# Reordered output projection, up-projection preamble and down-projection: earlier weight preparation, just-in-time row loads and read-ahead

A Trainium2 kernel in Tile, reviewed for correctness before it was run.

## The reference

~~~python
import math
import jax, jax.numpy as jnp
from jax import lax
import numpy as np
D_MODEL = 1024
BATCH = 1
SEQ = 1024
DEPTH = 1
DEC_BATCH = 1
DEC_SEQ = 32
PAST_LEN = 1024
CHUNK = 64
Q_BLOCK = 128
H_A = 8
D_NOPE = 64
D_ROPE = 32
D_VA = 64
D_CQ = 256
D_CKV = 256
ROPE_BASE = 10000.0
H_B = 4
D_HB = 64
W_B = H_B * 2 * D_HB
D_MIX = H_A * D_VA + W_B
D_IN = D_CQ + D_CKV + D_ROPE + 3 * W_B
D_FF = 2816
CONV_W = 3
D_PLE = 256
ALPHA = (2 * DEPTH) ** 0.25
BETA = (8 * DEPTH) ** -0.25
EPS = 1e-5
kernel_name = "hymba_mla_diffattn_convglu_stream_step"
def _rms(x, g):
    xf = x.astype(jnp.float32)
    y = xf * lax.rsqrt(jnp.mean(xf * xf, -1, keepdims=True) + EPS)
    return (y * g.astype(jnp.float32)).astype(x.dtype)
def _ln(x, g, b):
    xf = x.astype(jnp.float32)
    mu = jnp.mean(xf, -1, keepdims=True)
    var = jnp.mean(jnp.square(xf - mu), -1, keepdims=True)
    y = (xf - mu) * lax.rsqrt(var + EPS)
    return (y * g.astype(jnp.float32) + b.astype(jnp.float32)).astype(x.dtype)
def _rope(x, pos):
    half = D_ROPE // 2
    inv = 1.0 / (ROPE_BASE ** (jnp.arange(half, dtype=jnp.float32) / half))
    ang = pos.astype(jnp.float32)[:, None] * inv[None, :]
    shape = (1, pos.shape[0]) + (1,) * (x.ndim - 3) + (half,)
    cos = jnp.cos(ang).reshape(shape)
    sin = jnp.sin(ang).reshape(shape)
    xf = x.astype(jnp.float32)
    x1, x2 = xf[..., :half], xf[..., half:]
    return jnp.concatenate([x1 * cos - x2 * sin, x1 * sin + x2 * cos], -1).astype(x.dtype)
def _alibi_slopes(n):
    return np.array([2.0 ** (-8.0 * (h + 1) / n) for h in range(n)], dtype=np.float32)
def _attend(q, k, v, q_pos, k_pos, slopes, coef, scale):
    b, sq, h, m, dk = q.shape
    bs = Q_BLOCK if sq % Q_BLOCK == 0 else sq
    nb = sq // bs
    k_chunk = k_pos // CHUNK
    coef32 = coef.astype(jnp.float32)
    def block(args):
        qb, pb = args
        s = jnp.einsum('bqhmd,bkhmd->bhmqk', qb, k).astype(jnp.float32) * scale
        if slopes is not None:
            dist = jnp.abs(pb[:, None] - k_pos[None, :]).astype(jnp.float32)
            s = s - slopes[None, :, None, None, None] * dist
        allowed = k_chunk[None, :] <= (pb // CHUNK)[:, None]
        s = jnp.where(allowed, s, -jnp.inf)
        p = jax.nn.softmax(s, axis=-1)
        w = jnp.einsum('bhmqk,hm->bhqk', p, coef32).astype(v.dtype)
        return jnp.einsum('bhqk,bkhd->bqhd', w, v)
    qs = jnp.moveaxis(q.reshape(b, nb, bs, h, m, dk), 1, 0)
    ps = q_pos.reshape(nb, bs)
    o = lax.map(block, (qs, ps))
    return jnp.moveaxis(o, 0, 1).reshape(b, sq, h, v.shape[-1])
def _token_mixers(x, pos, past, lp, layer_idx):
    b, s, _ = x.shape
    proj = x @ lp['w_in']
    o1 = D_CQ
    o2 = o1 + D_CKV
    o3 = o2 + D_ROPE
    o4 = o3 + W_B
    o5 = o4 + W_B
    c_q = _rms(proj[..., :o1], lp['g_cq'])
    c_kv = _rms(proj[..., o1:o2], lp['g_ckv'])
    k_r = _rope(proj[..., o2:o3], pos)
    dq = proj[..., o3:o4].reshape(b, s, H_B, 2, D_HB)
    dk = proj[..., o4:o5].reshape(b, s, H_B, 2, D_HB)
    dv = proj[..., o5:].reshape(b, s, H_B, 2 * D_HB)
    q = (c_q @ lp['w_uq']).reshape(b, s, H_A, D_NOPE + D_ROPE)
    q = jnp.concatenate([q[..., :D_NOPE], _rope(q[..., D_NOPE:], pos)], -1)
    if past is None:
        k_pos = pos
        c_all, kr_all, dk_all, dv_all = c_kv, k_r, dk, dv
    else:
        p_ckv, p_kr, p_dk, p_dv = past
        k_pos = jnp.arange(p_ckv.shape[1] + s)
        c_all = jnp.concatenate([p_ckv, c_kv], 1)
        kr_all = jnp.concatenate([p_kr, k_r], 1)
        dk_all = jnp.concatenate([p_dk, dk], 1)
        dv_all = jnp.concatenate([p_dv, dv], 1)
    sk = c_all.shape[1]
    k_nope = (c_all @ lp['w_uk']).reshape(b, sk, H_A, D_NOPE)
    v_a = (c_all @ lp['w_uv']).reshape(b, sk, H_A, D_VA)
    k_a = jnp.concatenate([k_nope, jnp.broadcast_to(kr_all[:, :, None, :], (b, sk, H_A, D_ROPE))], -1)
    o_a = _attend(q[:, :, :, None, :], k_a[:, :, :, None, :], v_a, pos, k_pos, None,
                  jnp.ones((H_A, 1), jnp.float32), (D_NOPE + D_ROPE) ** -0.5)
    lam_init = 0.8 - 0.6 * math.exp(-0.3 * layer_idx)
    f32 = jnp.float32
    lam = (jnp.exp(jnp.sum(lp['lambda_q1'].astype(f32) * lp['lambda_k1'].astype(f32)))
           - jnp.exp(jnp.sum(lp['lambda_q2'].astype(f32) * lp['lambda_k2'].astype(f32))) + lam_init)
    coef = jnp.broadcast_to(jnp.stack([jnp.ones_like(lam), -lam]), (H_B, 2))
    slopes = jnp.asarray(_alibi_slopes(H_B))
    o_b = _attend(dq, dk_all, dv_all, pos, k_pos, slopes, coef, D_HB ** -0.5)
    o_b = _rms(o_b, lp['g_subln']) * (1.0 - lam_init)
    mix = jnp.concatenate([o_a.reshape(b, s, H_A * D_VA), o_b.reshape(b, s, W_B)], -1)
    return mix @ lp['w_o'], (c_kv, k_r, dk, dv)
def _conv_ffn(h, conv_state, lp):
    b, s, _ = h.shape
    u = h @ lp['w_up']
    if conv_state is None:
        conv_state = jnp.zeros((b, CONV_W - 1, 2 * D_FF), u.dtype)
    up = jnp.concatenate([conv_state, u], 1)
    z = lp['conv_b'] + sum(up[:, j:j + s] * lp['conv_w'][j] for j in range(CONV_W))
    g, v = z[..., :D_FF], z[..., D_FF:]
    out = (jax.nn.gelu(g, approximate=False) * v) @ lp['w_down']
    return out, up[:, -(CONV_W - 1):]
def _layer(x, p_emb, pos, past, conv_state, lp, layer_idx):
    a, rows = _token_mixers(x, pos, past, lp, layer_idx)
    h = _ln(ALPHA * x + a, lp['ln1_g'], lp['ln1_b'])
    f, new_conv = _conv_ffn(h, conv_state, lp)
    h = _ln(ALPHA * h + f, lp['ln2_g'], lp['ln2_b'])
    gate = jax.nn.sigmoid(h @ lp['w_ple_gate'] + lp['b_ple_gate'])
    y = h + gate * (p_emb @ lp['w_ple_proj'])
    return y, rows + (new_conv,)
def setup_inputs(seed: int = 0) -> dict:
    key = jax.random.key(seed)
    ks = iter(jax.random.split(key, 48))
    def nrm(shape, scale=1.0):
        return jax.random.normal(next(ks), shape, jnp.float32) * scale
    L = DEPTH
    w_in = jnp.concatenate([nrm((L, D_MODEL, D_CQ + D_CKV + D_ROPE + 2 * W_B), D_MODEL ** -0.5),
                            nrm((L, D_MODEL, W_B), BETA * D_MODEL ** -0.5)], -1)
    return {
        'x_prompt': nrm((BATCH, SEQ, D_MODEL)),
        'x_sample': nrm((DEC_BATCH, DEC_SEQ, D_MODEL)),
        'cache_ckv': nrm((L, DEC_BATCH, PAST_LEN, D_CKV)),
        'cache_krope': nrm((L, DEC_BATCH, PAST_LEN, D_ROPE)),
        'cache_diff_k': nrm((L, DEC_BATCH, PAST_LEN, H_B, 2, D_HB)),
        'cache_diff_v': nrm((L, DEC_BATCH, PAST_LEN, H_B, 2 * D_HB), BETA),
        'state_ffn_conv': nrm((L, DEC_BATCH, CONV_W - 1, 2 * D_FF)),
        'p_prompt': nrm((L, BATCH, SEQ, D_PLE)),
        'p_sample': nrm((L, DEC_BATCH, DEC_SEQ, D_PLE)),
        'w_in': w_in,
        'g_cq': 1.0 + nrm((L, D_CQ), 0.01),
        'w_uq': nrm((L, D_CQ, H_A * (D_NOPE + D_ROPE)), D_CQ ** -0.5),
        'g_ckv': 1.0 + nrm((L, D_CKV), 0.01),
        'w_uk': nrm((L, D_CKV, H_A * D_NOPE), D_CKV ** -0.5),
        'w_uv': nrm((L, D_CKV, H_A * D_VA), BETA * D_CKV ** -0.5),
        'lambda_q1': nrm((L, D_HB), 0.1),
        'lambda_k1': nrm((L, D_HB), 0.1),
        'lambda_q2': nrm((L, D_HB), 0.1),
        'lambda_k2': nrm((L, D_HB), 0.1),
        'g_subln': 1.0 + nrm((L, 2 * D_HB), 0.01),
        'w_o': nrm((L, D_MIX, D_MODEL), BETA * D_MIX ** -0.5),
        'ln1_g': 1.0 + nrm((L, D_MODEL), 0.01),
        'ln1_b': nrm((L, D_MODEL), 0.01),
        'w_up': nrm((L, D_MODEL, 2 * D_FF), D_MODEL ** -0.5),
        'conv_w': nrm((L, CONV_W, 2 * D_FF), CONV_W ** -0.5),
        'conv_b': nrm((L, 2 * D_FF), 0.01),
        'w_down': nrm((L, D_FF, D_MODEL), BETA * D_FF ** -0.5),
        'ln2_g': 1.0 + nrm((L, D_MODEL), 0.01),
        'ln2_b': nrm((L, D_MODEL), 0.01),
        'w_ple_gate': nrm((L, D_MODEL, D_MODEL), D_MODEL ** -0.5),
        'b_ple_gate': nrm((L, D_MODEL), 0.01),
        'w_ple_proj': nrm((L, D_PLE, D_MODEL), D_PLE ** -0.5),
    }
def reference(x_prompt, x_sample, cache_ckv, cache_krope, cache_diff_k, cache_diff_v, state_ffn_conv,
              p_prompt, p_sample, w_in, g_cq, w_uq, g_ckv, w_uk, w_uv, lambda_q1, lambda_k1,
              lambda_q2, lambda_k2, g_subln, w_o, ln1_g, ln1_b, w_up, conv_w, conv_b, w_down,
              ln2_g, ln2_b, w_ple_gate, b_ple_gate, w_ple_proj):
    past_len = cache_ckv.shape[2]
    pos_p = jnp.arange(x_prompt.shape[1])
    pos_s = past_len + jnp.arange(x_sample.shape[1])
    y_p, y_s = x_prompt, x_sample
    new_p, new_s = [], []
    for i in range(DEPTH):
        lp = {'w_in': w_in[i], 'g_cq': g_cq[i], 'w_uq': w_uq[i], 'g_ckv': g_ckv[i], 'w_uk': w_uk[i],
              'w_uv': w_uv[i], 'lambda_q1': lambda_q1[i], 'lambda_k1': lambda_k1[i],
              'lambda_q2': lambda_q2[i], 'lambda_k2': lambda_k2[i], 'g_subln': g_subln[i],
              'w_o': w_o[i], 'ln1_g': ln1_g[i], 'ln1_b': ln1_b[i], 'w_up': w_up[i],
              'conv_w': conv_w[i], 'conv_b': conv_b[i], 'w_down': w_down[i], 'ln2_g': ln2_g[i],
              'ln2_b': ln2_b[i], 'w_ple_gate': w_ple_gate[i], 'b_ple_gate': b_ple_gate[i],
              'w_ple_proj': w_ple_proj[i]}
        y_p, st_p = _layer(y_p, p_prompt[i], pos_p, None, None, lp, i)
        past = (cache_ckv[i], cache_krope[i], cache_diff_k[i], cache_diff_v[i])
        y_s, st_s = _layer(y_s, p_sample[i], pos_s, past, state_ffn_conv[i], lp, i)
        new_p.append(st_p)
        new_s.append(st_s)
    sp = [jnp.stack([st[j] for st in new_p]) for j in range(5)]
    ss = [jnp.stack([st[j] for st in new_s]) for j in range(5)]
    return (y_p, y_s, sp[0], sp[1], sp[2], sp[3], sp[4], ss[0], ss[1], ss[2], ss[3], ss[4])
_first_inputs = setup_inputs
def setup_inputs(seed=0):
    import zlib
    import numpy as np
    out = dict(_first_inputs(seed))
    spreads = {}
    factors = {'cache_ckv': 5.967,
     'cache_krope': 8.0,
     'g_cq': 8.0,
     'w_uq': 3.209,
     'g_ckv': 5.363,
     'w_uk': 3.465,
     'w_uv': 2.687,
     'g_subln': 8.0,
     'ln1_g': 5.529,
     'ln1_b': 5.722,
     'conv_b': 8.0,
     'ln2_g': 6.089,
     'ln2_b': 6.502,
     'b_ple_gate': 8.0}
    for name, (base, spread) in spreads.items():
        noise = np.random.default_rng([zlib.crc32(name.encode()), seed]).standard_normal(out[name].shape)
        drawn = base * np.exp(spread * noise) if base else spread * noise
        out[name] = __import__('jax').numpy.asarray(drawn.astype(out[name].dtype))
    for name, factor in factors.items():
        out[name] = (out[name] * factor).astype(out[name].dtype)
    return out
_narrow_inputs = setup_inputs
def setup_inputs(seed=0):
    out = dict(_narrow_inputs(seed))
    wider = {'g_subln': 8.48,
     'ln1_g': 4.74,
     'ln1_b': 4.64,
     'conv_b': 3.52,
     'ln2_g': 6.15,
     'ln2_b': 6.17,
     'b_ple_gate': 12.0}
    for name, times in wider.items():
        mean = out[name].mean()
        out[name] = (mean + times * (out[name] - mean)).astype(out[name].dtype)
    return out
_drawn_inputs = setup_inputs
def setup_inputs(seed=0):
    import zlib
    import numpy as np
    out = dict(_drawn_inputs(seed))
    spreads = {}
    factors = {'b_ple_gate': 3.719}
    for name, (base, spread) in spreads.items():
        noise = np.random.default_rng([zlib.crc32(name.encode()), seed]).standard_normal(out[name].shape)
        drawn = base * np.exp(spread * noise) if base else spread * noise
        out[name] = __import__('jax').numpy.asarray(drawn.astype(out[name].dtype))
    for name, factor in factors.items():
        out[name] = (out[name] * factor).astype(out[name].dtype)
    return out
~~~

## The kernel before

This version passed the check below.

Parts that the change does not touch are left out, as marked.

~~~python
import math
from contextlib import ExitStack
import concourse.bass as bass
import concourse.tile as tile
from concourse import mybir
from concourse._compat import with_exitstack
F32 = mybir.dt.float32
F32R = mybir.dt.float32r
AF = mybir.ActivationFunctionType
ALU = mybir.AluOpType
AX = mybir.AxisListType
D = 1024
SEQ = 1024
DEC = 32
H_A = 8
H_B = 4
D_FF = 2816
NF = D_FF // 128
ALPHA = 2.0 ** 0.25
EPS = 1e-5
LAM_INIT = 0.8 - 0.6 * math.exp(-0.3 * 0)
SCALE_A = 96.0 ** -0.5
SCALE_B = 64.0 ** -0.5
BIG = 3.0e38
T = 1058
S0 = 1026
NB = ((0, 354), (354, 352), (706, 352))
TOK = [(t * 128, 128) for t in range(8)] + [(S0, DEC)]
@with_exitstack
def layer(ctx: ExitStack, tc: tile.TileContext, a, o):
    nc = tc.nc
    PE, ACT, DVE, POOL, SP = nc.tensor, nc.scalar, nc.vector, nc.gpsimd, nc.sync
    cpool = ctx.enter_context(tc.tile_pool(name="cpool", bufs=1))
    HP = ctx.enter_context(tc.tile_pool(name="HP", bufs=22))
    SL = ctx.enter_context(tc.tile_pool(name="SL", bufs=4))
    ST = ctx.enter_context(tc.tile_pool(name="ST", bufs=2))
    SM = ctx.enter_context(tc.tile_pool(name="SM", bufs=4))
    PM = ctx.enter_context(tc.tile_pool(name="PM", bufs=4, space=bass.MemoryType.PSUM))
    PD = ctx.enter_context(tc.tile_pool(name="PD", bufs=2, space=bass.MemoryType.PSUM))
    DR = ctx.enter_context(tc.tile_pool(name="DR", bufs=1, space=bass.MemoryType.DRAM))
    uid = [0]
    def nm(s):
        uid[0] += 1
        return f"{s}{uid[0]}"
    def pair(shape=(128, 2, T), dt=F32R):
        return HP.tile(list(shape), dt, tag="h", name=nm("h"))
    def gpair(dt=F32):
        return [pair((128, 2, T), dt) for _ in range(2)]
    def slab(shape=(128, T), dt=F32):
        return SL.tile(list(shape), dt, tag="s", name=nm("s"))
    def stg(shape=(128, T), dt=F32):
        return ST.tile(list(shape), dt, tag="t", name=nm("t"))
    def pm(shape=(128, 512)):
        return PM.tile(list(shape), F32, tag="m", name=nm("pm"))
    def pd(shape=(128, 1024)):
        return PD.tile(list(shape), F32, tag="d", name=nm("pd"))
    def small(n, dt=F32, tag=None, bufs=None):
        return SM.tile([128, n], dt, tag=tag or f"sm{n}", name=nm("sm"), bufs=bufs)
    def f(ap):
        return ap.bitcast(F32)
    def sub(eng, out, x, y):
        return eng.tensor_tensor(out, x, y, ALU.subtract)
    def split(hi, lo, src, eng=None, pace=False):
        c = ACT.copy(hi, src)
        if pace:
# ... lines 66 to 69 left out
    def behind(ins, g):
        if g is not None:
            tc.add_manual_dep(
# ... lines 73 to 80 left out
    def paced(ins):
        return behind(ins, mark[0])
    def load(dst, src):
        return held(SP.dma_start(dst, src))
    def zero(ap):
        return held(POOL.memset(ap, 0.0))
    def scale(eng, out, x, s):
        return eng.tensor_scalar(out, x, s, 0.0, ALU.mult, ALU.add)
    def stage(srcs):
# ... lines 90 to 95 left out
        return st
    def parts(st, n, eng=None):
        w = pair()
        split(w[:, 0, :n], w[:, 1, :n], st[:, :n], eng)
        return w
    def wload(srcs, n, eng=None):
        return parts(stage(srcs), n, eng)
    def three(ps, pairs):
# ... lines 104 to 122 left out
    ident = cpool.tile([128, 128], F32, name="ident")
    SP.dma_start(ident, a["c_id"])
    neghalf = cpool.tile([128, 1], F32, name="neghalf")
    POOL.memset(neghalf, -0.5)
    def rstd(out, var, n, scale):
        v = small(n)
        w = v[: out.shape[0], :n]
# ... lines 130 to 218 left out
    rows_s = cpool.tile([DEC, 1024], F32, name="rows_s", tag="x4")
# ... lines 220 to 248 left out
    kr = cpool.tile([128, 9, 32], F32, name="kr")
# ... lines 250 to 261 left out
    lam = cpool.tile([128, 1], F32, name="lam")
# ... lines 263 to 266 left out
    ls = cpool.tile([128, 4], F32, name="ls")
# ... lines 268 to 273 left out
    g8 = cpool.tile([128, 128], F32, name="g8")
# ... lines 275 to 285 left out
    col = cpool.tile([128, 4], F32, name="col")
    load(col, a["c_col"])
    coef = cpool.tile([128, 1], F32, name="coef")
    DVE.tensor_scalar(coef, lam, col[:, 3:4], col[:, 2:3], ALU.mult, ALU.add)
    V = {}
    def sb_init():
# ... lines 292 to 301 left out
        V["ptl"] = cpool.tile([DEC, 128], F32, name="ptl", tag="ptl")
# ... lines 303 to 374 left out
    def prep_b(h):
        def bias():
            bm[h] = slab()
            if h == 0:
                load(bm[0][:, :1024], a["c_dist"])
            paced(scale(POOL, bm[h][:, :1024], bm[max(h - 1, 0)][:, :1024], 0.25 if h else -2.0))
        def keys(m):
# ... lines 382 to 384 left out
            K, Q = V["k"][:, m], pair()
# ... lines 386 to 415 left out
    sb_sum()
    def softmax_rows(ps, bias, n, sc, out, mx):
        DVE.tensor_tensor_reduce(out, ps, bias, -sc, BIG, ALU.add, ALU.min, mx)
    def chunks(n):
# ... lines 420 to 483 left out
    SWAP = [(i + 16) % 32 for i in range(32)]
    L = {"vt": {}, "qrp": {}}
    def latent_in(t):
# ... lines 487 to 493 left out
        for i, d in enumerate((L["cq"], L["ck"])):
            split(d[0][:, :, c0 : c0 + n], d[1][:, :, c0 : c0 + n], ps[:, 2 * i : 2 * i + 2, :n])
        if t == 8:
            for d in L["cq"] + L["ck"]:
# ... lines 498 to 512 left out
    def values(hf, t):
# ... lines 514 to 521 left out
        for e in range(2):
            split(d[:, :, e, 64 * e : 64 * e + 64], d[:, :, e, 64 - 64 * e : 128 - 64 * e], v[:, :, e])
    def keys_init():
        L["QK"] = QK = [[pair() for _ in range(2)] for _ in range(2)]
        L["krs"] = krs = cpool.tile([128, DEC], F32R, name="krs")
# ... lines 527 to 529 left out
        for e in range(2):
            split(QK[e][1][64:96, 0, :1024], QK[e][1][64:96, 1, :1024], kps[:32, :1024])
        kps = pm()
        PE.transpose(kps[:32, :DEC], kr[:DEC, 8], ident[:DEC, :DEC])
# ... lines 534 to 537 left out
        L["qsn"] = cpool.tile([128, 4, 64], F32, name="qs_nope", tag="y1")
        POOL.memset(L["qsn"], 0.0)
        L["qsr"] = cpool.tile([128, 2, 128], F32R, name="qs_rope", tag="y2")
    def mask_in():
        L["mask"] = SM.tile([128, 1024], mybir.dt.bfloat16, tag="sam", name="mask", bufs=1)
        st = stg()
        load(st[:, :1024], a["c_mask"])
        POOL.tensor_copy(L["mask"], st[:, :1024])
    def rotary(hf):
        def table(c0, n):
            L["tab"] = stg()
            load(L["tab"][:, : 2 * n].rearrange("p (a c) -> p a c", a=2), a["c_rq"].rearrange("a p c -> p a c")[:, :, c0 : c0 + n])
        def first(c0, n):
            wrv, cq, tab = L["wrv"], L["cq"], L["tab"]
# ... lines 552 to 557 left out
            ACT.copy(y, ps[:, :n])
            DVE.tensor_tensor(x, ps[:, :n], tab[:, :n], ALU.mult)
            DVE.stream_shuffle(y, y, SWAP)
            POOL.tensor_tensor(y, y, tab[:, n : 2 * n], ALU.mult)
        def second(c0, n):
            qrp = L["qrp"][hf]
            x, y = L["rot"]
            POOL.tensor_tensor(x, x, y, ALU.add)
            split(qrp[:, 0, c0 : c0 + n], qrp[:, 1, c0 : c0 + n], x, POOL)
            if c0 + n < T:
                return
            for j in range(4):
                r = slice(32 * j, 32 * j + 32)
                for part, rows in ((0, 0), (1, 32), (0, 64)):
                    ACT.copy(L["qsr"][rows : rows + 32, hf, 32 * j : 32 * j + 32], f(qrp[r, part, S0:T]))
        return [
            lambda: table(*NB[0]),
# ... lines 575 to 579 left out
    KB = ((0, 512), (512, 512))
    def prep_a(pr, park):
        hf, pp = pr // 2, pr % 2
        QK, j = L["QK"], 2 * pp
        def block(which, c0, n):
            if which == 0 and c0 == 0:
                qrp = L["qrp"][hf]
                if park:
                    L["park"] = slab()
                SP.dma_start(f(QK[0][0][64:96]), f(qrp[32 * j : 32 * j + 32]))
                if not park:
                    SP.dma_start(f(QK[1][0][64:96]), f(qrp[32 * j + 32 : 32 * j + 64]))
            cT = L["ck"] if which else L["cq"]
            ww = L["wqk"][:, :, 512 * which :]
# ... lines 594 to 597 left out
            cs = slice(c0, c0 + n)
            split(QK[0][which][0:64, 0, cs], QK[0][which][0:64, 1, cs], ps[0:64, :n])
            if park:
                ACT.copy(L["park"][64 * which : 64 * which + 64, cs], ps[64:128, :n])
            else:
                split(QK[1][which][0:64, 0, cs], QK[1][which][0:64, 1, cs], ps[64:128, :n])
            if c0 + n == T:
                for e in range(2):
# ... lines 606 to 608 left out
    def unpark(pr):
        hf, j = pr // 2, 2 * (pr % 2) + 1
        d, src = L["QK"][1], L["park"]
        SP.dma_start(f(d[0][64:96]), f(L["qrp"][hf][32 * j : 32 * j + 32]))
        for which in range(2):
            s = src[64 * which : 64 * which + 64, :1024]
            h, l = d[which][0:64, 0, :1024], d[which][0:64, 1, :1024]
            scale(POOL, h, s, 1.0)
            if which:
                DVE.tensor_tensor(l, s, f(h), ALU.subtract)
            else:
                sub(POOL, l, s, f(h))
    class UnitA:
# ... lines 622 to 624 left out
        def front(self):
# ... lines 626 to 628 left out
            Q, K = qk[0][:96], qk[1][:96]
            self.p = p = slab() if i % 4 or h in (2, 7) else stg()
            st = small(4, tag="ast", bufs=4)
            ps = pd()
            for c, w in chunks(n):
                three(ps[:, c : c + w], [(Q[:, 0, i * 128 : (i + 1) * 128], Q[:, 1, i * 128 : (i + 1) * 128],
                                          K[:, 0, c : c + w], K[:, 1, c : c + w])])
            softmax_rows(ps[:, :n], L["mask"][:, 896 - 128 * i : 1024], n, SCALE_A, p[:, :n], st[:, 0:1])
            ACT.activation(p[:, :n], p[:, :n], AF.Exp, bias=st[:, 0:1], scale=-1.0, accum_out=st[:, 1:2])
            DVE.reciprocal(st[:, 2:3], st[:, 1:2])
            UnitA.last = mark[0] = scale(POOL, p[:, :n], p[:, :n], st[:, 2:3])
        def back(self):
            h, i, p = self.h, self.i, self.p
# ... lines 642 to 650 left out
            for k0 in range(0, i + 1, 4):
# ... lines 652 to 655 left out
                d = pts[k0 // 4]
                UnitA.turned = split(d[:, 0, :kn, 128 * ib : 128 * ib + 128], d[:, 1, :kn, 128 * ib : 128 * ib + 128], pt[:, :kn])
            if ib:
                POOL.memset(f(pts[-1][:, :, (kt - 1) % 4, 0:128]), 0.0)
                return
            c = 256 * (j % 2)
            for k in range(kt):
                for hl in range(2):
                    PE.matmul(po[:, c : c + 256], vt[k // 4][:, k % 4, h % 4], pts[k // 4][:, hl, k % 4],
                              start=(k == 0 and hl == 0), stop=(k == kt - 1 and hl == 1))
            if j % 2 == 0:
                e = h % 2
                own, oth = slice(64 * e, 64 * e + 64), slice(64 - 64 * e, 128 - 64 * e)
                d = hd(L["mixA"], h // 2)[own, 256 * j : 256 * j + 512]
                ACT.copy(d, po[oth])
                DVE.tensor_tensor(d, po[own], d, ALU.add)
    def sa_query():
        x = pair((128, 2, T), F32)
        L["wukT"] = wukT = x[:, 0, :1024].rearrange("p (a b) -> p a b", a=4)
        st = stg()
        load(st[:, :1024].rearrange("p (k c) -> p k c", k=2), w_uk)
        for k in range(2):
            ps = pm((128, 4, 128))
# ... lines 679 to 682 left out
        for k in range(2):
            ps = pm()
            for pr in range(4):
                PE.matmul(ps[:, pr * 64 : pr * 64 + 64], wukT[:, pr, k * 128 : (k + 1) * 128], L["qsn"][:, pr], start=True, stop=True)
            split(qab[:, k, 0], qab[:, k, 1], ps[:, :256])
    def sa_load():
        L["cth"] = gpair(F32R)
        L["call"], L["pta"] = (pair((128, 8, 256), F32) for _ in range(2))
        load(L["call"], a["cache_ckv"].rearrange("(k p) c -> p k c", p=128))
    def sa_keys(k):
        cth, call = L["cth"], L["call"]
        for q in range(2):
            ps = pm()
            for j in range(4):
                PE.transpose(ps[:, j * 128 : (j + 1) * 128], call[:, 4 * q + j, k * 128 : (k + 1) * 128], ident)
            split(cth[0][:, k, 512 * q : 512 * q + 512], cth[1][:, k, 512 * q : 512 * q + 512], ps)
        for p in range(2):
            ACT.copy(cth[p][:, k, 1024:1056], f(L["ck"][p][:, k, S0:T]))
    def sa_rotary():
        crs = stg()[:, :256].rearrange("p (k c) -> p k c", k=8)
        load(crs, a["cache_kr"].rearrange("(k p) c -> p k c", p=128))
        krc = L["krc"] = pair()[:, 0]
        kps = pd()
# ... lines 706 to 711 left out
        L["ptal"] = cpool.tile([DEC, 256], F32, name="ptal", tag="ptl")
    def sa_scores(g):
        sb = L["sb", g] = slab()
        st = small(8, tag="bst", bufs=4)
        gs = slice(128 * g, 128 * g + 128)
        qab, cth, krc = L["qab"], L["cth"], L["krc"]
# ... lines 718 to 726 left out
        DVE.reduce_max(st[:, 0:1], sb[:, :1056], AX.X)
        DVE.tensor_scalar(st[:, 1:2], st[:, 0:1], -SCALE_A, None, ALU.mult)
        ACT.activation(sb[:, :1056], sb[:, :1056], AF.Exp, bias=st[:, 1:2], scale=SCALE_A, accum_out=st[:, 2:3])
        DVE.reciprocal(st[:, 3:4], st[:, 2:3])
        scale(POOL, sb[:, :1056], sb[:, :1056], st[:, 3:4])
    def sa_turn(g):
        sb = L["sb", g]
# ... lines 734 to 750 left out
    def sa_end():
        wv = stg()
        load(wv[:, :1024].rearrange("p (k c) -> p k c", k=2), w_uv)
        ola = L["ola"]
        ps = pm()
# ... lines 756 to 763 left out
    w_o = a["w_o"].rearrange("(k p) c -> p k c", p=128)
    wb = []
    def wo_block(c, N):
        per = 1024 // N
        return [wload([(0, 1024, w_o[:, (4 + i * per) % 8 : (4 + i * per) % 8 + per, c : c + N])], 1024) for i in range(8 // per)]
    units = [UnitB(h, i) for h in range(4) for i in range(7, -1, -1)]
    units += [UnitA(h, i) for h in range(8) for i in range(7, -1, -1)]
    def open_gate():
        gate[0] = UnitB.last
    hook(4, sb_end)
    for h in range(3):
        for k, st in enumerate(prep_b(h + 1)):
            hook(8 * h + 1 + k, st)
    for t in range(9):
# ... lines 778 to 781 left out
    hook(27, keys_init)
    for k, st in enumerate(rotary(0)):
        hook(26 + k, st)
    hook(30, mask_in, lambda: [st() for st in prep_a(0, False)])
    for t in range(8):
        hook(31, lambda t=t: values(0, t))
    for pr in range(1, 4):
        base = 32 + 16 * pr
        if pr == 2:
# ... lines 791 to 794 left out
            for t in range(8):
                hook(base - 11 + t // 2, lambda t=t: values(1, t))
            for k, st in enumerate(rotary(1)):
                hook(base - 12 + k, st)
        hook(base - 5, lambda pr=pr: [st() for st in prep_a(pr, True)])
        hook(base + 3, lambda pr=pr: unpark(pr))
    for n, s in enumerate((sa_load, sa_query, lambda: sa_keys(0), lambda: sa_keys(1), sa_rotary, lambda: sa_scores(0),
                           lambda: sa_scores(1), lambda: sa_turn(0), lambda: sa_turn(1), lambda: sa_values(0), lambda: sa_values(1), sa_end)):
        hook(84 + n, s)
    hook(94, lambda: gate.__setitem__(0, UnitA.last), lambda: wb.append(wo_block(0, 256)))
    waiting = []
    for n in range(len(units)):
# ... lines 807 to 809 left out
        units[n].front()
        waiting.append(units[n])
        while len(waiting) > (2 if n < 8 or n >= 32 else 3):
            waiting.pop(0).back()
    for n, u in enumerate(waiting):
        for s in hooks.get(len(units) + n, ()):
            s()
        u.back()
    mixA = L["mixA"]
    gate[0], mark[0] = UnitA.last, UnitA.turned
    acc = [pair((128, 2, 1024), F32) for _ in range(4)]
    acc_s = cpool.tile([DEC, 1024], F32, name="acc_s", tag="x4")
    order = (8, 7, 6, 5, 4, 3, 2, 1, 0)
    def arow(t):
        return acc[t // 2][:, t % 2] if t < 8 else acc_s
    mixp = {}
    msam = small(512, F32R, tag="sam", bufs=1).rearrange("p (k h c) -> p k h c", k=8, h=2)
    def mix_in(t):
        c0, n = TOK[t]
        d = mixp[t] = pair((128, 8, 2, 128)) if t < 8 else msam
        for i in range(4):
            src = (mixB if i < 2 else mixA)[i % 2][:, :, c0 : c0 + n]
            split(d[:, 2 * i : 2 * i + 2, 0, :n], d[:, 2 * i : 2 * i + 2, 1, :n], src, pace=t < 7)
    mix_in(8)
    def proj_rows(t, wk, N):
        n = TOK[t][1]
        ps = pm()
        d = mixp[t]
        if t < 8:
            three(ps[:, :N], [(d[:, k, 0], d[:, k, 1], *wk(k)) for k in range(8)])
            return ps[:, :N], None
        sample_rows(ps, lambda k: d[:, k].rearrange("p h c -> p (h c)"), wk, 8, N)
        return ps[:DEC, :N], ps[DEC : 2 * DEC, :N]
    def wo_at(ws, N):
        per = 1024 // N
        return lambda k: tuple(ws[k // per][:, hl, (k % per) * N : (k % per + 1) * N] for hl in (0, 1))
    def residual(t, c, N, ps, ps2):
        n = TOK[t][1]
        d = arow(t)[:n, c : c + N]
        mark[0] = DVE.scalar_tensor_tensor(d, d, ALPHA, ps, ALU.mult, ALU.add)
        if ps2 is not None:
            lo = small(512, tag="srow", bufs=2)
            ACT.copy(lo[:n, :N], ps2)
            DVE.tensor_tensor(d, d, lo[:n, :N], ALU.add)
    def unit(r, n):
        bs = small(12, tag="bn")
        mv = small(4, tag="mv")
        for i in range(2):
            DVE.bn_stats(bs[:n, 6 * i : 6 * i + 6], r[:, 512 * i : 512 * i + 512])
        DVE.bn_aggr(mv[:n, 0:2], bs[:n].rearrange("p (a b) -> p a b", a=2))
        rstd(mv[:n, 2:3], mv[:n, 1:2], 1, 1.0)
        DVE.tensor_scalar(r, r, mv[:n, 0:1], mv[:n, 2:3], ALU.subtract, ALU.mult)
    def norm(r, n, g, b, eng=None):
        unit(r, n)
        (eng or POOL).tensor_tensor(r, r, g[:n, :D], ALU.mult)
        (eng or POOL).tensor_tensor(r, r, b[:n, :D], ALU.add)
    for t in order:
        load(arow(t)[: TOK[t][1]], a["x_p"][t * 128 : (t + 1) * 128, :] if t < 8 else a["x_s"])
    wb.append(wo_block(256, 256))
    mix_in(order[1])
    for i in range(2):
        wb.append(wo_block(256 * (i + 2), 256))
        for m, t in enumerate(order):
            if i == 0 and 1 < m + 1 < 9:
                mix_in(order[m + 1])
            ps, ps2 = proj_rows(t, wo_at(wb[i], 256), 256)
            residual(t, 256 * i, 256, ps, ps2)
    hrow = [DR.tile([128, 1024], F32, name=nm("hrow")) for _ in range(8)]
    def h_rows(t):
        for i in (2, 3):
            ps, ps2 = proj_rows(t, wo_at(wb[i], 256), 256)
            residual(t, 256 * i, 256, ps, ps2)
        unit(arow(t)[: TOK[t][1]], TOK[t][1])
        if t < 8:
            SP.dma_start(hrow[t], arow(t))
    BW = 264
    NP = 7
    hC = {}
    def combos(b11, b12, b21, b22, t4, dst):
        t1, t2, t3, t4 = t4
        sub(DVE, t1, b12, b11)
        sub(DVE, t2, b22, t1)
        sub(DVE, t3, b22, b12)
        sub(DVE, t4, b21, t2)
        for i, src in enumerate((b11, b21, t2, t3, t1, t4, b22)):
            split(*dst(i), src)
    def hc_tiles(b):
        for i in range(NP):
            if (b, i) not in hC:
                hC[b, i] = pair((128, 4, 2, BW))
    def h_turn(t, d):
        n = TOK[t][1]
        ps = pd((128, 8, 128))
        for j in range(8):
            PE.transpose(ps[:, j, :n], arow(t)[:n, j * 128 : (j + 1) * 128], ident[:n, :n])
        for j in range(8):
            ACT.activation(d[:, j], ps[:, j, :n], AF.Identity, bias=lnT[:, 8 + j : 9 + j], scale=lnT[:, j : j + 1])
    def h_pair(b, q):
        t = 4 * (1 - b) + 2 * q
        hh = pair((128, 2, 8, 128), F32)
        for e in range(2):
            h_turn(t + e, hh[:, e])
        hc_tiles(b)
        tt = pair((128, 4, 4, 128), F32)
        cs = slice(128 * q, 128 * q + 128)
        combos(hh[:, 0, 0:4], hh[:, 1, 0:4], hh[:, 0, 4:8], hh[:, 1, 4:8], [tt[:, j] for j in range(4)],
               lambda i: (hC[b, i][:, :, 0, cs], hC[b, i][:, :, 1, cs]))
    def h_sample(b):
        ps = V["hs"]
        hc_tiles(b)
        tt = V["hs2"][:, 128 * b : 128 * b + 128].rearrange("p (j k c) -> p j k c", j=4, k=4)
        q = [ps[:, 4 * kh : 4 * kh + 4, 16 * b + 8 * h : 16 * b + 8 * h + 8] for kh in range(2) for h in range(2)]
        combos(*q, [tt[:, j] for j in range(4)], lambda i: (hC[b, i][:, :, 0, 256:BW], hC[b, i][:, :, 1, 256:BW]))
    NM = 2 * NF
    cp = cpool.tile([128, 6, NM], F32, name="cp", tag="y1")
    cst = stg()
    craw = cst[:NM, :768].rearrange("p (j c) -> p j c", j=6)
    SP.dma_start(craw[:, 0:3], a["conv_w"].rearrange("j (m p) -> m j p", p=128))
    SP.dma_start(craw[:, 3], a["conv_b"].rearrange("o (m p) -> m (o p)", p=128))
    SP.dma_start(craw[:, 4:6], a["state"].rearrange("j (m p) -> m j p", p=128))
    ps = pm()
    for j in range(6):
        PE.transpose(ps[:, j * NM : (j + 1) * NM], craw[:, j], ident[:NM, :NM])
    ACT.copy(cp.rearrange("p j m -> p (j m)"), ps[:, : 6 * NM])
    lnT = cpool.tile([128, 16], F32, name="lnT")
    for j, key in enumerate(("ln1_g", "ln1_b")):
        SP.dma_start(cst[8 * j : 8 * j + 8, 768:896], a[key].rearrange("o (m p) -> m (o p)", p=128))
    ps = pm()
    PE.transpose(ps[:, :16], cst[:16, 768:896], ident[:16, :16])
    ACT.copy(lnT, ps[:, :16])
    ucol = cpool.tile([128, 4, NM], F32, name="ucol", tag="y2")
    w_up = a["w_up"].rearrange("(k p) c -> p k c", p=128)
    w_dn = a["w_down"].rearrange("(k p) c -> p k c", p=128)
    def up_load(m):
        R = pair((128, 8, 2, 128), F32)
        for j in range(2):
            load(R[:, :, j], w_up[:, :, (m + j * NF) * 128 : (m + j * NF + 1) * 128])
        return R
    class UpWeights:
# ... lines 949 to 952 left out
        def part(self, i):
            if i == 1:
                S = pair((128, 4, 4, 128), F32)
                self.s = s1, s2, s3, s4 = [S[:, j] for j in range(4)]
                DVE.tensor_tensor(s1, self.a21, self.a22, ALU.add)
                sub(DVE, s2, s1, self.a11)
            if i == 2:
# ... lines 960 to 963 left out
            if i == 5:
                self.last = pair((128, 2, 2, 4, 128))
            w = self.last[:, i - 5] if i >= 5 else (stg if i == 4 else slab)((128, 2, 4, 128), F32R)
            split(w[:, 0], w[:, 1], src)
            self.w[i] = w
    class UpPair:
# ... lines 970 to 974 left out
        def at(self, j, b, h):
# ... lines 976 to 978 left out
            return v[:, 2 * (1 - b) : 2 * (1 - b) + 2, h], u[:, s : s + 8]
        def read(self, ps, j, b, h, add):
            d, ds = self.at(j, b, h)
            v, vs = ps[:, :256].rearrange("p (x c) -> p x c", c=128), ps[:, 256:BW]
            for x, y in ((d, v), (ds, vs)):
                if add:
                    UnitF[0] = DVE.tensor_tensor(x, y, x, ALU.add)
                else:
                    ACT.copy(x, y)
        def product(self, w, i, b):
            if i == 0 and (0, b) not in self.ps:
                x = pd()
                self.ps[0, 0], self.ps[0, 1] = self.ps.get((0, 0), x), x[:, 512:]
            if i in (1, 3):
                self.ps[i, b] = pm()
            ps = self.ps[0 if i % 2 == 0 else 3 if i == 5 else i, b]
            first = i in (0, 1, 3)
            for k in range(4):
                c = hC[b, i]
                PE.matmul(ps[:, :BW], w[:, 0, k], c[:, k, 0], start=first and k == 0, stop=False, skip_group_check=True)
                PE.matmul(ps[:, :BW], w[:, 0, k], c[:, k, 1], start=False, stop=False, skip_group_check=True)
                PE.matmul(ps[:, :BW], w[:, 1, k], c[:, k, 0], start=False, stop=k == 3, skip_group_check=True)
            j, h, add = ((0, 0, False), (0, 0, True), (1, 0, False), (1, 1, False), (1, 1, True), (1, 0, True), (0, 1, False))[i]
            self.read(ps, j, b, h, add)
        def finish(self):
            U, m = self.U, self.m
            z = pair((128, 2, T), F32)
            def tap(j, i):
                DVE.scalar_tensor_tensor(z[:, j], U[:, j, i : i + T], cp[:, i, m + j * NF : m + j * NF + 1], z[:, j], ALU.mult, ALU.add)
            def start():
                for j in range(2):
                    f_ = m + j * NF
                    ACT.copy(U[:, j, S0 : S0 + 2], cp[:, 4:6, f_])
                    POOL.tensor_copy(ucol[:, 0:2, f_], U[:, j, 1024:1026])
                    POOL.tensor_copy(ucol[:, 2:4, f_], U[:, j, T : T + 2])
                    ACT.activation(z[:, j], U[:, j, 0:T], AF.Identity, bias=cp[:, 3, f_ : f_ + 1], scale=cp[:, 0, f_ : f_ + 1])
            def gated():
                DVE.tensor_tensor(z[:, 0], z[:, 0], z[:, 1], ALU.mult)
                g = next(g for g, fs in enumerate(GROUPS) if m in fs)
                SP.dma_start(zd[g][:, m - GROUPS[g][0], :], z[:, 0])
            return [
                start,
                lambda: tap(0, 1),
                lambda: (tap(0, 2), ACT.activation(z[:, 0], z[:, 0], AF.Gelu)),
                lambda: tap(1, 1),
                lambda: tap(1, 2),
                gated,
            ]
    UnitF = [None]
    GROUPS = [list(range(0, 6)), list(range(6, 12)), list(range(12, 18)), list(range(18, 22))]
    zd = [DR.tile([128, len(fs), T], F32, name=nm("zd")) for fs in GROUPS]
    for t in order[:4]:
        h_rows(t)
    hs = slab()
    V["hs"], V["hs2"] = hs[:, :256].rearrange("p (k c) -> p k c", k=8), hs[:, 256:512]
    h_turn(8, V["hs"])
    h_rows(4)
    h_pair(0, 1)
    h_sample(0)
    h_rows(3)
    h_pair(0, 0)
    R = up_load(0)
    h_rows(2)
    wts = UpWeights(R)
    wts.part(0)
    wts.part(1)
    h_rows(1)
    for i in range(2, 5):
        wts.part(i)
    h_rows(0)
    u = UpPair(0)
    u.ps[0, 0] = pm()
    for i in range(3):
        u.product(wts.w[i], i, 0)
    h_pair(1, 1)
    for i in range(3, 5):
        u.product(wts.w[i], i, 0)
    h_sample(1)
    for i in range(5, NP):
        wts.part(i)
        u.product(wts.w[i], i, 0)
    h_pair(1, 0)
    R = up_load(1)
    nxt = UpWeights(R)
    todo = []
    gate[0] = None
    for m in range(NF):
        if m:
            u = UpPair(m)
        if m + 2 < NF:
            R = up_load(m + 2)
        for i in range(NP):
            for b in range(2) if m else (1,):
                u.product(wts.w[i], i, b)
            if m + 1 < NF:
                nxt.part(i)
            if todo:
                todo.pop(0)()
        todo = u.finish()
        if m + 1 < NF:
            wts = nxt
            nxt = UpWeights(R)
        if m == NF - 2:
            gate[0] = UnitF[0]
    for s in todo:
        s()
    acc = [pair((128, 2, 1024), F32) for _ in range(4)]
    def wdown(fs, eng=None):
        return [wload([(0, 1024, w_dn[:, fi])], 1024, eng) for fi in fs]
    def z_in(g, t):
        c0, n = TOK[t]
        K = len(GROUPS[g])
        d = pair((128, K, 2, n))
        st = stg((128, K, 128))
        load(st[:, :, :n], zd[g][:, :, c0 : c0 + n])
        split(d[:, :, 0], d[:, :, 1], st[:, :, :n])
        return [d[:, k] for k in range(K)]
    def down_rows(g, t, ws, z, c):
        n = TOK[t][1]
        K = len(GROUPS[g])
        ps = pm()
        wk = lambda k: (ws[k][:, 0, c : c + 512], ws[k][:, 1, c : c + 512])
        if t < 8:
            three(ps, [(z[k][:, 0], z[k][:, 1], *wk(k)) for k in range(K)])
        else:
            sample_rows(ps, lambda k: z[k].rearrange("p h c -> p (h c)"), wk, K, 512)
        d = arow(t)[:n, c : c + 512]
        if g == 0:
            DVE.scalar_tensor_tensor(d, d, ALPHA, ps[:n], ALU.mult, ALU.add)
        else:
            DVE.tensor_tensor(d, ps[:n], d, ALU.add)
        if t == 8:
            lo = small(512, tag="srow", bufs=2)
            ACT.copy(lo[:n], ps[n : 2 * n])
            DVE.tensor_tensor(d, d, lo[:n], ALU.add)
    ln1 = [slab() for _ in range(2)]
    for i, key in enumerate(("ln1_g", "ln1_b")):
        load(ln1[i][:, :D], a[key].to_broadcast([128, D]))
    gate_last = UnitF[0]
    for g in range(3):
        ws = wdown(GROUPS[g])
        for t in order:
            if g == 0:
                n = TOK[t][1]
                r = arow(t)[:n]
                if t < 8:
                    load(r, hrow[t])
                DVE.tensor_tensor(r, r, ln1[0][:n, :D], ALU.mult)
                DVE.tensor_tensor(r, r, ln1[1][:n, :D], ALU.add)
            z = z_in(g, t)
            for c in (0, 512):
                down_rows(g, t, ws, z, c)
        if g == 0:
            gate[0] = gate_last
    ps = pm()
    for j in range(4):
        PE.transpose(ps[:NM, j * 128 : (j + 1) * 128], ucol[:, j], ident)
    urow = small(512, tag="srow", bufs=2)
    ACT.copy(urow[:NM], ps[:NM])
    for j in range(4):
        d = o["conv_p"] if j < 2 else o["conv_s"]
        SP.dma_start(d[j % 2].rearrange("(m p) -> m p", p=128), urow[:NM, j * 128 : (j + 1) * 128])
    ws = wdown(GROUPS[3])
    w_gate = a["w_gate"].rearrange("(k p) c -> p k c", p=128)
    wg = [wload([(0, 1024, w_gate[:, k])], 1024, POOL if k % 2 else None) for k in range(8)]
    tabs = [pair((128, 2, T), F32) for _ in range(2)]
    for i, key in enumerate(("ln2_g", "ln2_b", "b_gate")):
        load(tabs[i // 2][:, i % 2, :D], a[key].to_broadcast([128, D]))
    w_pp = a["w_proj"].rearrange("(k p) c -> p k c", p=128)
    wp = [wload([(0, 1024, w_pp[:, k])], 1024, POOL) for k in range(2)]
    pT, h2 = {}, {}
    def p_in(t):
        n = TOK[t][1]
        st = stg()
        load(st[:n, :256], a["p_p"][t * 128 : (t + 1) * 128, :] if t < 8 else a["p_s"])
        ps = pm((128, 4, 128))
        for k in range(2):
            PE.transpose(ps[:, k, :n], st[:n, k * 128 : (k + 1) * 128], ident[:n, :n])
        d = pT[t] = small(512, F32R, tag="srow", bufs=2).rearrange("p (k h c) -> p k h c", k=2, h=2)
        split(d[:, :, 0, :n], d[:, :, 1, :n], ps[:, :2, :n])
    def y_norm(t):
        z = z_in(3, t)
        for c in (0, 512):
            down_rows(3, t, ws, z, c)
        norm(arow(t)[: TOK[t][1]], TOK[t][1], tabs[0][:, 0], tabs[0][:, 1])
    def y_cols(t):
        n = TOK[t][1]
        r = arow(t)[:n]
        h2[t] = [slab((128, 8, 128), F32R) for _ in range(2)]
        ps = pd((128, 8, 128))
        for j in range(8):
            PE.transpose(ps[:, j, :n], r[:, j * 128 : (j + 1) * 128], ident[:n, :n])
        split(h2[t][0][:, :, :n], h2[t][1][:, :, :n], ps[:, :, :n])
    def y_rows(t):
        n = TOK[t][1]
        r = arow(t)[:n]
        y = stg()
        hh, hl = h2[t]
        for c in (0, 512):
            ps = pm()
            three(ps[:n], [(hh[:, k, :n], hl[:, k, :n], wg[k][:, 0, c : c + 512], wg[k][:, 1, c : c + 512]) for k in range(8)])
            d = y[:n, c : c + 512]
            DVE.tensor_tensor(d, ps[:n], tabs[1][:n, 0, c : c + 512], ALU.add)
            ACT.activation(d, d, AF.Sigmoid)
            ps = pm()
            three(ps[:n], [(pT[t][:, k, 0, :n], pT[t][:, k, 1, :n], wp[k][:, 0, c : c + 512], wp[k][:, 1, c : c + 512]) for k in range(2)])
            DVE.tensor_tensor(d, ps[:n], d, ALU.mult)
            dst = o["y_p"][t * 128 : (t + 1) * 128, c : c + 512] if t < 8 else o["y_s"][:, c : c + 512]
            (POOL if t else DVE).tensor_tensor(d, d, r[:, c : c + 512], ALU.add)
            SP.dma_start(dst, d)
    LEAD = 6
    for t in order[:LEAD]:
        y_norm(t)
    y_cols(order[0])
    for m, t in enumerate(order):
        for u in order[m + LEAD : m + LEAD + 1]:
            y_norm(u)
        p_in(t)
        if m + 1 < 9:
            y_cols(order[m + 1])
        y_rows(t)
_NAMES = {
# ... lines 1201 to 1213 left out
_OUTS = [
# ... lines 1215 to 1222 left out
def _constants():
# ... lines 1224 to 1227 left out
    pos = np.arange(1056, dtype=f32)
    ang = (pos[:, None] * inv[None, :]).astype(f32)
    cos, sin = np.cos(ang).astype(f32), np.sin(ang).astype(f32)
    c = {"c_id": np.eye(128, dtype=f32)}
# ... lines 1232 to 1236 left out
    rq[0][:, :, :, cols] = cos.T
    rq[1][:, 0, :, cols] = -sin[:, None, :]
    rq[1][:, 1, :, cols] = sin[:, None, :]
    c["c_rq"] = rq.reshape(2, 128, T)
    p = np.arange(128)[:, None]
    s = np.arange(1024)[None, :] - 896
    barred = (s // 64) > (p // 64)
    c["c_dist"] = np.where(barred, f32(1e30), np.abs(p - s)).astype(f32)
    c["c_mask"] = np.where(barred, f32(-1e30), f32(0.0)).astype(f32)
    q = (np.arange(128) % 32)[:, None]
    c["c_ds"] = np.abs(1024 + q - np.arange(1056)[None, :]).astype(f32)
    r = np.arange(128)
    col = np.zeros((128, 4), f32)
# ... lines 1250 to 1255 left out
def kernel(**inputs):
    import numpy as _np
    import concourse.bacc as _bacc
    import concourse.tile as _tile
    from concourse import mybir as _mybir
    from concourse.bass_utils import run_bass_kernel_spmd as _run
# ... lines 1262 to 1265 left out
    for k, v in data.items():
        arrays[f"in_{k}"] = v
        a[k] = nc.dram_tensor(f"in_{k}", v.shape, _mybir.dt.from_np(v.dtype), kind="ExternalInput").ap()
    for k, s, _ in _OUTS:
        o[k] = nc.dram_tensor(f"out_{k}", s, F32, kind="ExternalOutput").ap()
# ... lines 1271 to 1275 left out
~~~

## The change

The change hides load and weight-splitting time at the phase borders. Residual rows of x are brought in two steps ahead of the output projection instead of all at once. The last half of `w_o` becomes one 512-wide block, and the first up-projection weights are prepared during the second projection pass. The first down-projection weights are split inside the last up-projection trip, the last gating steps move into the down-projection, and `z` tiles are read two rows ahead across groups.

~~~diff
--- before.py
+++ after.py
@@ -862,27 +862,14 @@
     def norm(r, n, g, b, eng=None):
         unit(r, n)
         (eng or POOL).tensor_tensor(r, r, g[:n, :D], ALU.mult)
         (eng or POOL).tensor_tensor(r, r, b[:n, :D], ALU.add)
-    for t in order:
+    def x_back(t):
         load(arow(t)[: TOK[t][1]], a["x_p"][t * 128 : (t + 1) * 128, :] if t < 8 else a["x_s"])
-    wb.append(wo_block(256, 256))
-    mix_in(order[1])
-    for i in range(2):
-        wb.append(wo_block(256 * (i + 2), 256))
-        for m, t in enumerate(order):
-            if i == 0 and 1 < m + 1 < 9:
-                mix_in(order[m + 1])
-            ps, ps2 = proj_rows(t, wo_at(wb[i], 256), 256)
-            residual(t, 256 * i, 256, ps, ps2)
-    hrow = [DR.tile([128, 1024], F32, name=nm("hrow")) for _ in range(8)]
-    def h_rows(t):
-        for i in (2, 3):
-            ps, ps2 = proj_rows(t, wo_at(wb[i], 256), 256)
-            residual(t, 256 * i, 256, ps, ps2)
-        unit(arow(t)[: TOK[t][1]], TOK[t][1])
-        if t < 8:
-            SP.dma_start(hrow[t], arow(t))
+    for t in order[:2]:
+        x_back(t)
+    for t in order[1:3]:
+        mix_in(t)
     BW = 264
     NP = 7
     hC = {}
     def combos(b11, b12, b21, b22, t4, dst):
@@ -902,9 +889,12 @@
         ps = pd((128, 8, 128))
         for j in range(8):
             PE.transpose(ps[:, j, :n], arow(t)[:n, j * 128 : (j + 1) * 128], ident[:n, :n])
         for j in range(8):
-            ACT.activation(d[:, j], ps[:, j, :n], AF.Identity, bias=lnT[:, 8 + j : 9 + j], scale=lnT[:, j : j + 1])
+            if j % 2:
+                DVE.tensor_scalar(d[:, j], ps[:, j, :n], lnT[:, j : j + 1], lnT[:, 8 + j : 9 + j], ALU.mult, ALU.add)
+            else:
+                ACT.activation(d[:, j], ps[:, j, :n], AF.Identity, bias=lnT[:, 8 + j : 9 + j], scale=lnT[:, j : j + 1])
     def h_pair(b, q):
         t = 4 * (1 - b) + 2 * q
         hh = pair((128, 2, 8, 128), F32)
         for e in range(2):
@@ -1026,64 +1016,87 @@
             ]
     UnitF = [None]
     GROUPS = [list(range(0, 6)), list(range(6, 12)), list(range(12, 18)), list(range(18, 22))]
     zd = [DR.tile([128, len(fs), T], F32, name=nm("zd")) for fs in GROUPS]
+    for i in range(2):
+        for m, t in enumerate(order):
+            if i == 0:
+                if m == 1:
+                    wb.append(wo_block(256, 256))
+                if 2 < m + 2 < 9:
+                    x_back(order[m + 2])
+                    if m:
+                        mix_in(order[m + 2])
+            elif m == 0:
+                wb.append(wo_block(512, 512))
+                wts = UpWeights(up_load(0))
+            if i == 1 and m < NP:
+                wts.part(m)
+            ps, ps2 = proj_rows(t, wo_at(wb[i], 256), 256)
+            residual(t, 256 * i, 256, ps, ps2)
+    hrow = [DR.tile([128, 1024], F32, name=nm("hrow")) for _ in range(8)]
+    def h_rows(t):
+        ps, ps2 = proj_rows(t, wo_at(wb[2], 512), 512)
+        residual(t, 512, 512, ps, ps2)
+        unit(arow(t)[: TOK[t][1]], TOK[t][1])
+        if t < 8:
+            SP.dma_start(hrow[t], arow(t))
     for t in order[:4]:
         h_rows(t)
-    hs = slab()
+    hs = small(512, tag="sam", bufs=1)
     V["hs"], V["hs2"] = hs[:, :256].rearrange("p (k c) -> p k c", k=8), hs[:, 256:512]
     h_turn(8, V["hs"])
     h_rows(4)
     h_pair(0, 1)
     h_sample(0)
     h_rows(3)
     h_pair(0, 0)
-    R = up_load(0)
     h_rows(2)
-    wts = UpWeights(R)
-    wts.part(0)
-    wts.part(1)
     h_rows(1)
-    for i in range(2, 5):
-        wts.part(i)
+    h_pair(1, 1)
+    h_sample(1)
     h_rows(0)
     u = UpPair(0)
     u.ps[0, 0] = pm()
-    for i in range(3):
-        u.product(wts.w[i], i, 0)
-    h_pair(1, 1)
-    for i in range(3, 5):
-        u.product(wts.w[i], i, 0)
-    h_sample(1)
-    for i in range(5, NP):
-        wts.part(i)
+    for i in range(NP):
         u.product(wts.w[i], i, 0)
     h_pair(1, 0)
-    R = up_load(1)
-    nxt = UpWeights(R)
+    nxt = UpWeights(up_load(1))
+    gate[0] = None
+    acc = {}
+    wrows, wfirst = {}, []
+    def wd_load(fi):
+        wrows[fi // 2] = pair((128, 2, 1024), F32)
+        load(wrows[fi // 2], w_dn[:, fi : fi + 2])
+    def wd_part(fi):
+        w = pair()
+        split(w[:, 0, :1024], w[:, 1, :1024], wrows[fi // 2][:, fi % 2])
+        wfirst.append(w)
     todo = []
-    gate[0] = None
     for m in range(NF):
         if m:
             u = UpPair(m)
         if m + 2 < NF:
             R = up_load(m + 2)
+        else:
+            wd_load(2 * (m + 2 - NF))
         for i in range(NP):
             for b in range(2) if m else (1,):
                 u.product(wts.w[i], i, b)
             if m + 1 < NF:
                 nxt.part(i)
+            elif i < 6:
+                if i == 2:
+                    wd_load(4)
+                wd_part(i)
             if todo:
                 todo.pop(0)()
         todo = u.finish()
         if m + 1 < NF:
             wts = nxt
             nxt = UpWeights(R)
         if m == NF - 2:
             gate[0] = UnitF[0]
-    for s in todo:
-        s()
-    acc = [pair((128, 2, 1024), F32) for _ in range(4)]
     def wdown(fs, eng=None):
         return [wload([(0, 1024, w_dn[:, fi])], 1024, eng) for fi in fs]
     def z_in(g, t):
         c0, n = TOK[t]
@@ -1113,33 +1126,49 @@
             DVE.tensor_tensor(d, d, lo[:n], ALU.add)
     ln1 = [slab() for _ in range(2)]
     for i, key in enumerate(("ln1_g", "ln1_b")):
         load(ln1[i][:, :D], a[key].to_broadcast([128, D]))
+    def row_back(t):
+        n = TOK[t][1]
+        if t < 8 and t // 2 not in acc:
+            acc[t // 2] = pair((128, 2, 1024), F32)
+        r = arow(t)[:n]
+        if t < 8:
+            load(r, hrow[t])
+        DVE.tensor_tensor(r, r, ln1[0][:n, :D], ALU.mult)
+        DVE.tensor_tensor(r, r, ln1[1][:n, :D], ALU.add)
     gate_last = UnitF[0]
+    ahead = {}
+    def z_ahead(g, t):
+        if g == 0:
+            row_back(t)
+        ahead[g, t] = z_in(g, t)
+    ws = wfirst
+    for t in order[:2]:
+        z_ahead(0, t)
     for g in range(3):
-        ws = wdown(GROUPS[g])
-        for t in order:
+        for m, t in enumerate(order):
+            for c in (0, 512):
+                down_rows(g, t, ws, ahead[g, t], c)
+            if m + 2 < 9:
+                z_ahead(g, order[m + 2])
+            else:
+                z_ahead(g + 1, order[m - 7])
             if g == 0:
-                n = TOK[t][1]
-                r = arow(t)[:n]
-                if t < 8:
-                    load(r, hrow[t])
-                DVE.tensor_tensor(r, r, ln1[0][:n, :D], ALU.mult)
-                DVE.tensor_tensor(r, r, ln1[1][:n, :D], ALU.add)
-            z = z_in(g, t)
-            for c in (0, 512):
-                down_rows(g, t, ws, z, c)
-        if g == 0:
-            gate[0] = gate_last
+                for st in todo[:1]:
+                    todo.pop(0)()
+            if m == 4:
+                nxt = wdown(GROUPS[g + 1])
+        ws = nxt
+        gate[0] = gate_last
     ps = pm()
     for j in range(4):
         PE.transpose(ps[:NM, j * 128 : (j + 1) * 128], ucol[:, j], ident)
     urow = small(512, tag="srow", bufs=2)
     ACT.copy(urow[:NM], ps[:NM])
     for j in range(4):
         d = o["conv_p"] if j < 2 else o["conv_s"]
         SP.dma_start(d[j % 2].rearrange("(m p) -> m p", p=128), urow[:NM, j * 128 : (j + 1) * 128])
-    ws = wdown(GROUPS[3])
     w_gate = a["w_gate"].rearrange("(k p) c -> p k c", p=128)
     wg = [wload([(0, 1024, w_gate[:, k])], 1024, POOL if k % 2 else None) for k in range(8)]
     tabs = [pair((128, 2, T), F32) for _ in range(2)]
     for i, key in enumerate(("ln2_g", "ln2_b", "b_gate")):
@@ -1156,9 +1185,9 @@
             PE.transpose(ps[:, k, :n], st[:n, k * 128 : (k + 1) * 128], ident[:n, :n])
         d = pT[t] = small(512, F32R, tag="srow", bufs=2).rearrange("p (k h c) -> p k h c", k=2, h=2)
         split(d[:, :, 0, :n], d[:, :, 1, :n], ps[:, :2, :n])
     def y_norm(t):
-        z = z_in(3, t)
+        z = ahead.get((3, t)) or z_in(3, t)
         for c in (0, 512):
             down_rows(3, t, ws, z, c)
         norm(arow(t)[: TOK[t][1]], TOK[t][1], tabs[0][:, 0], tabs[0][:, 1])
     def y_cols(t):
~~~

## The check

The check is the build for the chip, then a run in the instruction-level simulator with its race detector on. The run must end, and the outputs must be finite and agree with the reference within bounds. The ways it can end:

A. it passes
B. a data race: two accesses to the same memory (SBUF, PSUM or DRAM) that nothing orders, a PSUM bank conflict among them
C. a semaphore race: a wait that different increments can meet, or an increment or clear that is not ordered with a wait and can change what the wait sees
D. deadlock or hang: instructions wait on each other for ever, whether the build finds the cycle, the simulator stops, or the run times out
E. NaN or inf turns up in an output or on the way
F. wrong values: finite, but they differ from the reference by more than the check allows
G. a read of memory that was never written or still holds another tile's data, or an access out of bounds
H. the build refuses the kernel: no space, an operand or instruction that the hardware rules do not allow, or a check of the builder such as low-precision accumulation
I. the chip stops the program with an error

## The review, before the run

**Residual rows, the new `x_back` schedule.** This place deserves the least trust. The old code ran `load(arow(t)...)` for all nine entries of `order = (8, 7, 6, 5, 4, 3, 2, 1, 0)`. The new code calls `x_back` in two places.
- `for t in order[:2]: x_back(t)` covers t = 8 and 7.
- In pass `i == 0`, `if 2 < m + 2 < 9: x_back(order[m + 2])` is false at m = 0, because 2 < 2 fails. It runs for m = 1 to 6, which gives order[3] to order[8], that is t = 5, 4, 3, 2, 1, 0.

Nothing calls `x_back(order[2])`, so t = 6 is never loaded. The inner `if m: mix_in(...)` only makes sense if m = 0 enters the branch. `mix_in` of t = 6 is done beforehand by `order[1:3]`, but the x row is not.

`arow(6)` is `acc[3][:, 0]`. The tile `acc[3]` gets its slot from `x_back(7)`, which writes only `acc[3][:, 1]`. At i = 0, m = 2, `residual(6, 0, 256, ...)` runs `DVE.scalar_tensor_tensor(d, d, ALPHA, ps, ...)` and reads `acc[3][:, 0, 0:256]` as an input. No earlier instruction writes those bytes for this tile. The slot is one of 22 in HP that the attention phase has already cycled through, so the bytes still belong to an earlier tile and the simulator refuses the read. In a fresh slot they would be NaN.

**HP slots (22), to see whether the build stops earlier.**
- Pass i = 0: mixA and mixB 4, wb[0] 2, wb[1] 2, acc 4, mixp 8 make 20.
- Pass i = 1: acc 4, mixp 8, wb[1] 2, wb[2] 4, R, S and `last` make 21.
- `h_pair(1, 1)`: mixp[0], acc[0], wb[2] 4, `last` and hC[0] 7 make 14. With hh, tt and six hC[1] tiles this is 22. tt is free before the seventh, so it fits exactly.
- Up loop: hC 14, two U, z, two `last`, two R and S make 22, as before. In the last two trips `wrows` take the place of R, and hC tiles die as `wd_part` allocates.
- Down loop: ws 6, next weights 6, acc 4, U and z 2, z tiles 3 make 21.
- Tail: ws 4, acc 4, z 2, wg 8, tabs 2, wp 2 make 22.

No slot deadlock appears.

**SL and ST.** Parts 0 to 3 hold all four slabs until the b = 1 products of m = 0. `hs` moved to the `sam` tag, so it no longer competes. Part 4 holds one ST slot, and no staging comes between it and its last use.

**`sam` slot.** `msam`'s last reader is `h_rows(8)`, before `h_turn(8, V["hs"])`. Both tiles are 2048 bytes.

**PSUM.** `h_turn` now reads one bank from ScalarE and VectorE. The Trainium skill's PSUM page says such reads collide if simultaneous. Tile orders same-bank accesses of one tensor, and the existing `rotary` code already relies on this with `ACT.copy(y, ps...)` beside a DVE read. The scale and bias order in `tensor_scalar` matches the activation.

**Wide `w_o` block.** per = 2 gives k blocks 4–5, 6–7, 0–1, 2–3, which matches the mixB-first layout of `mixp`. A 512-column output is one bank.

**Read-ahead.** m = 7 and 8 fetch `order[0]` and `order[1]` of the next group, and `row_back` runs only for g == 0. `y_norm` consumes `ahead[3, t]` for those two rows.

**Deferred gating.** Six `todo` steps drain over nine trips of g = 0. The `zd[3]` write for m = 21 precedes its first read at g = 2, and `ucol` is written before its transpose.

**Weights.** `wfirst` holds six pairs with the same hi/lo layout as `wload`. `nxt` is set at m = 4 before `ws = nxt`.

Only the missing row 6 stays open, and it is read before any row of `y` is formed.

Chances: A 3%, B 3%, C 1%, D 3%, E 8%, F 3%, G 76%, H 2%, I 1%.

Forecast: G

## The result

The version read memory that it had not written, or went out of bounds.

~~~text
RuntimeError: Attempt to read data for sbuf tensor h1023_6315 (id: 541) accessed memory that's potentially conflicting with
  - h951_5942 (line 46, id: 507)
~~~

## The repair

A later version passed the same check. Against the failing version:

~~~diff
--- before.py
+++ after.py
@@ -859,19 +859,19 @@
         DVE.bn_aggr(mv[:n, 0:2], bs[:n].rearrange("p (a b) -> p a b", a=2))
         rstd(mv[:n, 2:3], mv[:n, 1:2], 1, 1.0)
         DVE.tensor_scalar(r, r, mv[:n, 0:1], mv[:n, 2:3], ALU.subtract, ALU.mult)
     def norm(r, n, g, b, eng=None):
         unit(r, n)
         (eng or POOL).tensor_tensor(r, r, g[:n, :D], ALU.mult)
         (eng or POOL).tensor_tensor(r, r, b[:n, :D], ALU.add)
     def x_back(t):
         load(arow(t)[: TOK[t][1]], a["x_p"][t * 128 : (t + 1) * 128, :] if t < 8 else a["x_s"])
-    for t in order[:2]:
+    for t in order[:3]:
         x_back(t)
     for t in order[1:3]:
         mix_in(t)
     BW = 264
     NP = 7
     hC = {}
     def combos(b11, b12, b21, b22, t4, dst):
         t1, t2, t3, t4 = t4
         sub(DVE, t1, b12, b11)
~~~

## Why

The fault is a row block of `x` that is never loaded. The old code filled every residual row with `for t in order:` around `load(arow(t)...)`. The change spreads those loads over two places.

The first is `for t in order[:2]: x_back(t)`. With `order = (8, 7, 6, 5, 4, 3, 2, 1, 0)` it loads t = 8 and t = 7.

The second is in the first projection pass:

- `if 2 < m + 2 < 9:` guards `x_back(order[m + 2])`.
- At m = 0 the guard asks 2 < 2 and fails.
- It holds for m = 1 to 6, which loads order[3] to order[8], that is t = 5, 4, 3, 2, 1, 0.

`order[2]`, which is t = 6, falls between the two and gets no load.

`arow(6)` is `acc[3][:, 0]`, the first 4096 bytes per partition of that tile. `x_back(7)` gives `acc[3]` its slot but writes only `acc[3][:, 1]`. The tile is therefore live with half of its bytes never written.

The first read comes in pass i = 0 at m = 2. `residual(6, 0, 256, ...)` runs `DVE.scalar_tensor_tensor(d, d, ALPHA, ps, ALU.mult, ALU.add)`, whose input `d` is `acc[3][:, 0, 0:256]`. HP has 22 slots under one tag, and the attention phase has used them before, so those bytes still belong to an earlier tile. The simulator refuses such a read.

The message fits this. Both `h1023_6315` and `h951_5942` carry the `h` prefix that `pair` hands to `nm`. Line 46 of the file is `return HP.tile(list(shape), dt, tag="h", name=nm("h"))`. A newer HP tile was thus read where an older HP tile's bytes remained.

The repair changes one line, `for t in order[:2]:` to `for t in order[:3]:`. The early loads now cover t = 8, 7, 6, and the guarded loads cover the other six. All nine rows are then written before their first `residual`. This is a cure and does not merely silence the check: the right values of `x` reach the residual sum, and the repaired version agreed with the reference. Changing the guard so that m = 0 also calls `x_back(order[2])` would have the same effect; that is not run.

No other part of the change was touched by the repair. The 512-wide `w_o` block, the earlier `UpWeights` parts, `hs` under the `sam` tag, the DVE half of `h_turn`, the read-ahead of `z` and the deferred `todo` steps all stayed as they were, and the version passed. None of them caused this failure.

The evidence does not settle two small points. The counter in `nm` is shared by several helpers, and some of their calls are left out above, so `h1023` cannot be counted out as `acc[3]` from the print. Which buffer `h951` was is also open. The one-line repair that adds exactly the load of row 6 makes the identification of `acc[3]` very likely.

## On a chip

Yes. Nothing in the kernel fills `acc[3][:, 0]` before the read, so a chip would use whatever an earlier tile left in that slot in place of `x` for tokens 768 to 895. The output rows of those tokens would be wrong, and through the three-tap convolution so would the next two; this rests on the code, and no chip run is shown.

## The review in hindsight

The review named the fault and the letter. The deciding step was to enumerate both load sites against `order` instead of accepting the guard as a pipeline prologue: "Nothing calls `x_back(order[2])`, so t = 6 is never loaded." It then followed the missing row to its tile and half, noted that `x_back(7)` gives the tile its slot, and found the first reader, `residual(6, 0, 256, ...)`. That led to a refused read of an old tile's bytes, and so to G.

The inner `if m:` was a useful second sign. It excludes only m = 0, a trip that the outer guard never lets in.

The count of HP slots is thinner at the last up-projection trips, where "hC tiles die as `wd_part` allocates" is stated without numbers. The later version kept that code and passed, so the conclusion there held.

## What to carry to other kernels

When one load loop is split into a prologue and a look-ahead inside a later loop, list the indices each part covers and check that the union is the whole range. Here the prologue covered 0 to 1 and the look-ahead 3 to 8. A condition that can never be false inside its outer guard, such as `if m:` under `2 < m + 2`, is a hint that the bound and the body may disagree and a reason to list the indices; it is no fault in itself, and the repaired version still has it. Where one tile holds two rows, a write to one row does not make the other readable.
